# A change to a kernel

A Trainium2 kernel in Tile for eight cores. Each change is traced through the code before it is run; then its result is given, and at the end why.

## The inputs

From the reference program:

~~~python
D_MODEL = 2048
BATCH = 1
SEQ = 512
DEPTH = 1
W_CONV = D_MODEL // 2
CONV_GROUPS = 8
W_MLSTM = D_MODEL - W_CONV
N_HEADS_M = 4
HEAD_DIM_M = W_MLSTM // N_HEADS_M
CONV_WIDTH = 3
CHUNK = 64
D_FF = 5632
LN_EPS = 1e-5
HEAD_NORM_EPS = 1e-6
N_IN = 3 * W_CONV + 4 * W_MLSTM + 2 * N_HEADS_M
kernel_name = "hybrid_shortconv_mlstm_convffn_deepnorm"
_drawn_inputs = setup_float32
def setup_float32(seed: int = 0) -> dict:
    key = jax.random.key(0)
    ks = jax.random.split(key, 16)
    beta = (8 * DEPTH) ** -0.25
    nrm = jax.random.normal
    x = nrm(ks[0], (BATCH, SEQ, D_MODEL), jnp.float32)
    col_scale = jnp.ones((N_IN,), jnp.float32)
    col_scale = col_scale.at[2 * W_CONV:3 * W_CONV].set(beta)
    col_scale = col_scale.at[3 * W_CONV + 2 * W_MLSTM:3 * W_CONV + 3 * W_MLSTM].set(beta)
    w_in = nrm(ks[1], (DEPTH, D_MODEL, N_IN), jnp.float32) * (D_MODEL ** -0.5) * col_scale
    b_i = 0.1 * nrm(ks[2], (DEPTH, N_HEADS_M), jnp.float32)
    b_f = jnp.linspace(3.0, 6.0, N_HEADS_M, dtype=jnp.float32) + 0.1 * nrm(ks[3], (DEPTH, N_HEADS_M), jnp.float32)
    b_gates = jnp.concatenate([b_i, b_f], axis=-1)
    w_sc_conv = nrm(ks[4], (DEPTH, CONV_WIDTH, W_CONV), jnp.float32) * (CONV_WIDTH ** -0.5)
    mh_gain = 1.0 + 0.02 * nrm(ks[5], (DEPTH, W_MLSTM), jnp.float32)
    w_out = nrm(ks[6], (DEPTH, D_MODEL, D_MODEL), jnp.float32) * (D_MODEL ** -0.5) * beta
    ln1_g = 1.0 + 0.02 * nrm(ks[7], (DEPTH, D_MODEL), jnp.float32)
    ln1_b = 0.02 * nrm(ks[8], (DEPTH, D_MODEL), jnp.float32)
    w_up = nrm(ks[9], (DEPTH, D_MODEL, 2 * D_FF), jnp.float32) * (D_MODEL ** -0.5)
    w_ffn_conv = nrm(ks[10], (DEPTH, CONV_WIDTH, 2 * D_FF), jnp.float32) * (CONV_WIDTH ** -0.5)
    b_ffn_conv = 0.02 * nrm(ks[11], (DEPTH, 2 * D_FF), jnp.float32)
    w_down = nrm(ks[12], (DEPTH, D_FF, D_MODEL), jnp.float32) * (D_FF ** -0.5) * beta
    ln2_g = 1.0 + 0.02 * nrm(ks[13], (DEPTH, D_MODEL), jnp.float32)
    ln2_b = 0.02 * nrm(ks[14], (DEPTH, D_MODEL), jnp.float32)
    return {"x": x, "w_in": w_in, "b_gates": b_gates, "w_sc_conv": w_sc_conv,
            "mh_gain": mh_gain, "w_out": w_out, "ln1_g": ln1_g, "ln1_b": ln1_b,
            "w_up": w_up, "w_ffn_conv": w_ffn_conv, "b_ffn_conv": b_ffn_conv,
            "w_down": w_down, "ln2_g": ln2_g, "ln2_b": ln2_b}
def setup_float32(seed=0):
    import zlib
    import numpy as np
    out = dict(_drawn_inputs(seed))
    spreads = {}
    factors = {'mh_gain': 21.367,
     'ln1_g': 2.709,
     'ln1_b': 2.721,
     'b_ffn_conv': 6.774,
     'ln2_g': 7.7,
     'ln2_b': 7.74}
    for name, (base, spread) in spreads.items():
        noise = np.random.default_rng([zlib.crc32(name.encode()), seed]).standard_normal(out[name].shape)
        drawn = base * np.exp(spread * noise) if base else spread * noise
        out[name] = __import__('jax').numpy.asarray(drawn.astype(out[name].dtype))
    for name, factor in factors.items():
        out[name] = (out[name] * factor).astype(out[name].dtype)
    return out
def setup_inputs():
    return {k: jnp.asarray(v).astype(jnp.bfloat16) for k, v in setup_float32(0).items()}
~~~

## The kernel

This version passes the check below. Lines that stand in the diff are not repeated here, as marked.

~~~python
from concourse import bass, mybir
from concourse.libnrt import (
    PhysicalAddress,
    TRN2_NUM_CORES_PER_NODE,
    get_dma_mask_from_physical,
    logical_to_physical_core_id,
)
S = 512
D = 2048
FF = 5632
ALPHA = 2.0 ** 0.25
LN_EPS = 1e-5
HN_EPS = 1e-6
GROUPS = [list(range(8))]
NODE = TRN2_NUM_CORES_PER_NODE
def input_shard_spec():
    c = ("core_a", "core_b", "hbm")
    p = ("hbm", "core_a", "core_b")
    return {
        "x": (None, None, "hbm"),
        "w_in": (None, "hbm", None),
        "w_out": (None, None, p),
        "w_down": (None, None, p),
        "w_sc_conv": (None, None, c),
        "mh_gain": (None, c),
        "ln2_g": (None, p),
        "ln2_b": (None, p),
    }
def _col(r):
    return 4 * (r % 2) + r // 2
def _partners(node_id_4):
    phys = [logical_to_physical_core_id(lg, node_id_4, trn_type="TRN2") for lg in range(NODE)]
    out = {}
    for lg, p in enumerate(phys):
        q = phys[lg ^ 1]
        out[p] = (q, get_dma_mask_from_physical(p, q))
    return out
def kernel(tc, ins, outs):
    nc = tc.nc
    bf = mybir.dt.bfloat16
    f32 = mybir.dt.float32
    A = mybir.ActivationFunctionType
    M = mybir.AluOpType
    E = mybir.EngineType
    ds = bass.ds
    pid = nc.partition_id()
    x, w_in, w_up, w_dn, w_out = ins["x"], ins["w_in"], ins["w_up"], ins["w_down"], ins["w_out"]
    same = _partners(0) == _partners(1)
    ctxs = []
    def enter(c):
        v = c.__enter__()
        ctxs.append(c)
# ... lines 53 to 59 stand in the diff
    wua = P.tile([128, 2, 8, 2, CA], bf, name="wua")
    wub = P.tile([128, 2, 8, 2, 704 - CA], bf, name="wub")
    wuh = P.tile([128, 2, 8, 2, 64], bf, name="wuh")
    zg = [P.tile([128, 8, S], bf, name=f"zg{j}") for j in range(2)]
    prm = P.tile([128, 128], bf, name="prm")
    prb = P.tile([64, 128], bf, name="prb")
    pe_ = P.tile([128, 36], f32, name="pe_")
    pf = P.tile([128, 44], f32, name="pf")
    gb = P.tile([128, 16, 2], bf, name="gb")
    own = P.tile([128, 2, 2], f32, name="own")
    idb = P.tile([128, 128], bf, name="idb")
    idf = P.tile([128, 128], f32, name="idf")
    onesf = P.tile([128, 128], f32, name="onesf")
    triu = P.tile([128, 128], f32, name="triu")
    mhalf = P.tile([128, 4], f32, name="mhalf")
    l2g = P.tile([128, 256], bf, name="l2g")
    l2b = P.tile([128, 256], bf, name="l2b")
    zb = P.tile([128, 2, S], bf, name="zb")
    x1a = P.tile([128, 2, S], bf, name="x1a")
    rbc = P.tile([128, S], f32, name="rbc")
    nbc = P.tile([128, S], f32, name="nbc")
    GB = P.tile([128, 11, 2], f32, name="GB")
    stg = P.tile([128, 8, 8], f32, name="stg")
    junk = P.tile([1, 4], f32, name="junk")
    early_cm = tc.sbuf_pool(name="early", bufs=1)
    EP = early_cm.__enter__()
    w1_cm = tc.sbuf_pool(name="wk1", bufs=2)
    W = w1_cm.__enter__()
    xT = EP.tile([128, 8, S], bf, name="xT")
    wo = EP.tile([128, 16, 256], bf, name="wo")
    ycv = EP.tile([128, 8, S], bf, name="ycv")
    yml = EP.tile([128, 8, S], bf, name="yml")
    sqk = EP.tile([128, 4, S], bf, name="sqk")
    rqk = EP.tile([128, 4, S], bf, name="rqk")
    mqk = EP.tile([128, 4, S], bf, name="mqk")
    sgt = EP.tile([128, 4, 8], f32, name="sgt")
    rgt = EP.tile([128, 4, 8], f32, name="rgt")
    sv = EP.tile([128, 2, S], bf, name="sv")
    rv = EP.tile([128, 2, S], bf, name="rv")
    sx = [EP.tile([128, S], bf, name=f"sx{i}") for i in range(4)]
    rx = [EP.tile([128, S], bf, name=f"rx{i}") for i in range(4)]
    vall = EP.tile([128, 2, 4, 128], bf, name="vall")
    onesb = EP.tile([128, 1], bf, name="onesb")
    win = EP.tile([128, 8, 7, 256], bf, name="win")
    wg = EP.tile([128, 8, 8], bf, name="wg")
    warm = EP.tile([128, S], bf, name="warm")
    head = pid // 2
    par = pid % 2
    enter(tc.manual_schedule())
    nc.vector.memset(warm[:], 0.0)
    wir = w_in[0, :, 0:7168].rearrange("(k p) (j c) -> p k j c", p=128, j=7)
    def load_win(k0, kn, j, e=nc.sync):
        e.dma_start(out=win[:, k0:k0 + kn, j, :], in_=wir[:, k0:k0 + kn, j, ds(head * 256, 256)])
    ahead = nc.scalar.partition_id() // 2
    for k in range(8):
        nc.sync.dma_start_transpose(out=xT[:, k, :], in_=x[0, :, k * 128:(k + 1) * 128])
        nc.scalar.dma_start(out=win[:, k, 3:6, :], in_=wir[:, k, 3:6, ds(ahead * 256, 256)])
    nc.gpsimd.dma_start(out=wg[:], in_=w_in[0, :, 7168:7176].rearrange("(k p) c -> p k c", p=128))
    nc.vector.memset(onesf[:], 1.0)
    nc.gpsimd.affine_select(out=idf[:], in_=onesf[:], pattern=[[1, 128]], compare_op=M.is_equal,
                            fill=0.0, base=0, channel_multiplier=-1)
    nc.gpsimd.affine_select(out=triu[:], in_=onesf[:], pattern=[[1, 128]], compare_op=M.is_ge,
                            fill=0.0, base=0, channel_multiplier=-1)
    bgt = P.tile([128, 8], bf, name="bgt")
    bg = P.tile([128, 2], f32, name="bg")
    nc.gpsimd.dma_start(out=bgt[:], in_=ins["b_gates"][0:1, :].broadcast_to([128, 8]))
    nc.gpsimd.dma_start(out=prb[0:3, :], in_=ins["w_sc_conv"][0])
    nc.gpsimd.dma_start(out=prb[3:4, :], in_=ins["mh_gain"][0:1, :])
    nc.gpsimd.dma_start(out=prb[4:20, :], in_=ins["ln1_g"][0].rearrange("(j c) -> j c", c=128))
    nc.gpsimd.dma_start(out=prb[20:36, :], in_=ins["ln1_b"][0].rearrange("(j c) -> j c", c=128))
    wfc, bfc = ins["w_ffn_conv"], ins["b_ffn_conv"]
    nc.gpsimd.memset(prm[:], 0.0)
    q = nc.gpsimd
    for h, base in ((0, 0), (1, FF)):
        for t in range(3):
            q.dma_start(out=prm[h * 15 + t * 5:h * 15 + t * 5 + 5, :],
                        in_=wfc[0, t, ds(pid * 704 + base, 640)].rearrange("(j c) -> j c", c=128))
        q.dma_start(out=prm[30:33, h * 64:h * 64 + 64], in_=wfc[0, :, ds(pid * 704 + base + 640, 64)])
        q.dma_start(out=prm[33 + 5 * h:38 + 5 * h, :],
                    in_=bfc[0, ds(pid * 704 + base, 640)].rearrange("(j c) -> j c", c=128))
        q.dma_start(out=prm[43:44, h * 64:h * 64 + 64], in_=bfc[0:1, ds(pid * 704 + base + 640, 64)])
    q.dma_start(out=l2g[:], in_=ins["ln2_g"][0:1, :].broadcast_to([128, 256]))
    q.dma_start(out=l2b[:], in_=ins["ln2_b"][0:1, :].broadcast_to([128, 256]))
    nc.vector.memset(mhalf[:], -0.5)
    nc.vector.memset(onesb[:], 1.0)
# ... lines 145 to 154 stand in the diff
    for k in range(0, 16, 2):
        nc.sync.dma_start(out=wo[:, k:k + 2, :], in_=wor[:, k:k + 2, :])
    wur = w_up[0].rearrange("(h r j p) f -> p j r h f", h=2, r=4, j=2, p=128)
    def load_up(t, c0, cn, j, st_):
        for r in range(0, 8, st_):
            for h, base in ((0, 0), (1, FF)):
                src = wur[:, j, r // 2, :, :] if st_ == 2 else wur[:, j, r // 2, r % 2:r % 2 + 1, :]
                nc.sync.dma_start(out=t[:, j, r:r + st_, h, :], in_=src[:, :, ds(pid * 704 + base + c0, cn)])
    load_up(wua, 0, CA, 0, 2)
    load_up(wua, 0, CA, 1, 2)
    load_up(wub, CA, 704 - CA, 0, 1)
    cc_cm = tc.collective(replica_groups=GROUPS,
                          shared_outs=[ycv[:], yml[:], zg[0][:], zg[1][:], stg[:], rgt[:], rqk[:], rv[:], rx[0][:], rx[1][:], rx[2][:], rx[3][:]], sems=12)
    g1t = [mm_tile() for _ in range(6)]
    gp = PT.tile([128, 4, 8], f32, name="tp", tag="tp")
    def p1(i, k):
        j, h = 3 + i // 2, i % 2
        nc.tensor.matmul(g1t[i][:], lhsT=win[:, k, j, h * 128:(h + 1) * 128], rhs=xT[:, k, :], start=(k == 0), stop=(k == 7))
    def p1g(k):
        for b in range(4):
            nc.tensor.matmul(gp[:, b, :], lhsT=xT[:, k, b * 128:(b + 1) * 128], rhs=wg[:, k, :],
                             start=False, stop=(k == 7 and b == 3))
    nc.tensor.matmul(gp[:].rearrange("p b c -> p (b c)"), lhsT=warm[:, 0:128], rhs=warm[:, 0:32], start=True, stop=False)
    KM = 5
    for k in range(KM):
        for i in range(6):
            p1(i, k)
        if k > 0:
            p1g(k - 1)
    for k in range(KM, 8):
        p1(0, k)
    for k in range(KM - 1, 8):
        p1g(k)
    for i in range(1, 6):
        for k in range(KM, 8):
            p1(i, k)
    nc.vector.tensor_copy(sgt[:], gp[:])
    nc.scalar.mul(sqk[:, 0, :], g1t[0][:], 1.0 / 16.0)
    nc.scalar.mul(sqk[:, 1, :], g1t[1][:], 1.0 / 16.0)
# ... lines 194 to 206 stand in the diff
    xdone = W.tile([128, 8], bf, name="xdone", bufs=1)
    nc.gpsimd.tensor_copy(xdone[:], xT[:, :, 0])
    cc = cc_cm.__enter__()
    sems = cc.sems
    npeer = bin(_partners(0)[0][1]).count("1")
    def pair_send(dst_ap, src, sem):
        for arm in tc.SwitchCoreId([E.Pool], n=NODE if same else 4 * NODE):
            dst, mask = _partners(arm.node_id_4 & 1)[arm.pa.phys]
            pa = PhysicalAddress.from_phys(dst)
            cc.remote_dma(dst_ap, src, remote_sem=sem, pid=pa.pnc, routing_id=pa.rid, dma_engine_mask=mask)
        cc.wait_inc(sem, npeer, acquire=[dst_ap])
    xo = W.tile([128, 2, S], bf, name="xo", bufs=1)
    nc.gpsimd.tensor_copy(xo[:], xT[:, ds(head * 2, 2), :])
    pair_send(rgt[:], sgt[:], sems[0])
    gs = W.tile([128, 4, 8], f32, name="gs", bufs=1)
    nc.vector.tensor_copy(bg[:, 0:1], bgt[:, ds(head, 1)])
    nc.vector.tensor_scalar(bg[:, 1:2], bgt[:, ds(head + 4, 1)], -1.0, None, op0=M.mult)
    nc.vector.tensor_tensor(gs[:], sgt[:], rgt[:], op=M.add)
    nc.vector.tensor_copy(sv[:, 1, :], g1t[5][:])
    pair_send(rqk[:], sqk[:], sems[1])
    pair_send(rv[:], sv[:], sems[2])
    sp_ = W.tile([128, 4], f32, name="sp_", bufs=1)
# ... lines 229 to 261 stand in the diff
        nc.gpsimd.tensor_copy(own[:, 0, :], pe_[:, ds(4 + 8 * par + 2 * head, 2)])
        nc.gpsimd.tensor_copy(own[:, 1, :], pe_[:, ds(20 + 8 * par + 2 * head, 2)])
    ch = W.tile([128, S + 2], bf, name="ch", bufs=1)
    nc.gpsimd.memset(ch[:, 0:2], 0.0)
# ... lines 266 to 279 stand in the diff
    for b in range(4):
        n = S - 128 * b
        Dm = W.tile([128, n], f32, name=f"Dm{b}", bufs=1)
        nc.scalar.activation(Dm[:, 0:n], Mb[:, b * 128:S], A.Exp, bias=acol[:, b:b + 1], scale=-1.0)
        nc.gpsimd.affine_select(out=Dm[:, 0:128], in_=Dm[:, 0:128], pattern=[[1, 128]], compare_op=M.is_ge,
                                fill=0.0, base=0, channel_multiplier=-1)
        Dms.append(Dm)
    mx = W.tile([128, 4, 128], f32, name="mx", tag="fa", bufs=3)
# ... lines 288 to 294 stand in the diff
      for b in range(4):
# ... lines 296 to 304 stand in the diff
            for s in range(b + 1):
                nc.tensor.matmul(npz.rearrange("p (h e) -> p h e", h=2), lhsT=ST[s][:, (b - s) * 128:(b - s + 1) * 128],
                                 rhs=vall[:, :, s, :], start=(s == 0), stop=(s == b))
# ... lines 308 to 316 stand in the diff
        st = W.tile([128, n], bf, name=f"st{b}", bufs=1)
        nc.vector.tensor_tensor(st[:, 0:n], spo[b], Dms[b][:, 0:n], op=M.mult)
        ST.append(st)
    for j in range(2):
        nc.gpsimd.tensor_scalar(xg[:, j, :], xo[:, j, :], own[:, 0, j:j + 1], ALPHA, op0=M.mult, op1=M.mult)
    mc = W.tile([128, 4], f32, name="mc", bufs=1)
    nc.vector.tensor_reduce(mc[:], mx[:], axis=mybir.AxisListType.X, op=M.add)
    nc.vector.tensor_tensor(mc[:], nF[:], mc[:], op=M.subtract)
# ... lines 325 to 348 stand in the diff
    nc.vector.reciprocal(dn_[:, 1], dn_[:, 0])
    nc.vector.tensor_tensor(dn_[:, 2], mv[:, :, 1], dn_[:, 1], op=M.mult)
# ... lines 351 to 363 stand in the diff
                                dn_[:, 3, b:b + 1], op0=M.subtract, op1=M.mult)
    htp = PT.tile([128, S], bf, name="tp", tag="tp")
# ... lines 366 to 375 stand in the diff
        for r in range(8):
            nc.tensor.matmul(zp[j][:], lhsT=wo[:, 8 * half + r, j * 128:(j + 1) * 128], rhs=src[:, r, :],
                             start=(half == 0 and r == 0), stop=(half == 1 and r == 7))
    def w_mm(out, i, j, r, rhs, start, stop):
        if i < 10:
            c = (i // 2) * 128
            w = wua[:, j, r, i % 2, c:c + 128] if c < CA else wub[:, j, r, i % 2, c - CA:c - CA + 128]
# ... lines 383 to 398 stand in the diff
    nc.vector.tensor_scalar(hgs[:], htp[:], hg2[:], None, op0=M.mult)
    ymm = W.tile([128, S], bf, name="ymm", bufs=1)
# ... lines 401 to 407 stand in the diff
        if j:
            zmm(1, 0, ycv)
        zmm(j, 1, yml)
        nc.vector.scalar_tensor_tensor(zs[j][:], zp[j][:], own[:, 0, j:j + 1], xg[:, j, :], op0=M.mult, op1=M.add)
        cc.remote_dma_broadcast_einops(zg[j][:], zs[j][:], remote_sem=sems[9 + j], repeat="R p f -> S p R f")
        cc.wait_inc(sems[9 + j], 16, acquire=[zg[j][:]])
        nc.vector.scalar_tensor_tensor(zb[:, j, :], xo[:, j, :], ALPHA, zp[j][:], op0=M.mult, op1=M.add)
# ... lines 415 to 420 stand in the diff
                src = sq[j][:] if o else zb[:, j, :]
                nc.tensor.matmul(stp[:, b, o:o + 1], lhsT=src[:, b * 128:(b + 1) * 128], rhs=onesb[:],
                                 start=(j == 0), stop=(j == 1))
    sts = W.tile([128, 8], f32, name="sts", bufs=1)
# ... lines 425 to 430 stand in the diff
    L_cm = tc.sbuf_pool(name="late", bufs=1)
    L = L_cm.__enter__()
    w2_cm = tc.sbuf_pool(name="wk2", bufs=2)
    W = w2_cm.__enter__()
    hg = [L.tile([128, 8, S], bf, name=f"hg{i}") for i in range(5)]
    wd = L.tile([128, 8, 5, 256], bf, name="wd")
    wdh = L.tile([128, 4, 256], bf, name="wdh")
    hh = L.tile([128, 8, S], bf, name="hh")
    st2g = L.tile([128, 4, 8, 6], f32, name="st2g")
    yog = [L.tile([128, 8, 256], bf, name=f"yog{b}") for b in range(4)]
    cc_cm = tc.collective(replica_groups=GROUPS,
                          shared_outs=[t[:] for t in hg] + [hh[0:64], st2g[:]] + [t[:] for t in yog], sems=14)
    wdr = w_dn[0].rearrange("(r f) c -> f r c", r=8)
    for h in range(2):
        nc.sync.dma_start(out=wdh[64 * h:64 * h + 64], in_=wdr[640:704].rearrange("f (r h) c -> f h r c", h=2)[:, h])
# ... lines 446 to 465 stand in the diff
    tot = W.tile([128, 4, 2], f32, name="tot", bufs=1)
    nc.vector.tensor_reduce(tot[:].rearrange("p b o -> p (b o)"), stg[:].rearrange("p r c -> p c r"),
                            axis=mybir.AxisListType.X, op=M.add)
# ... lines 469 to 493 stand in the diff
    for u in ub:
        nc.gpsimd.memset(u[:, 0:2], 0.0)
    accs = {}
    nbs = {}
    us = {}
    cnt = [0]
    def tap(i):
        return [pf[:, t * 5 + i // 2 + 15 * (i % 2):][:, 0:1] if i < 10 else pf[:, 30 + t:31 + t] for t in range(3)]
    def nbias(i):
        nb = W.tile([128, S], bf, name="nb", bufs=3)
        nc.gpsimd.tensor_scalar(nb[:], nbc[:], GB[:, i, 0:1], GB[:, i, 1:2], op0=M.mult, op1=M.add)
        nbs[i] = nb
    def s1(i):
        tt = W.tile([128, S], bf, name="tt")
        nc.vector.tensor_tensor(tt[:], ups[i][:], rbc[:], op=M.mult)
        u = ub[cnt[0] % 3]
        cnt[0] += 1
        nc.vector.tensor_tensor(u[:, 2:S + 2], tt[:], nbs[i][:], op=M.add)
        bc = pf[:, 33 + 5 * (i % 2) + i // 2:][:, 0:1] if i < 10 else pf[:, 43:44]
        a0 = W.tile([128, S], bf, name="a0")
        nc.scalar.activation(a0[:], u[:, 2:S + 2], A.Identity, scale=tap(i)[2], bias=bc)
        b1 = W.tile([128, S], bf, name="b1")
        nc.scalar.activation(b1[:], u[:, 1:S + 1], A.Copy, scale=tap(i)[1])
        us[i] = (u, a0, b1)
    def s3(i):
        u, a0, b1 = us[i]
        a1 = W.tile([128, S], bf, name="a1")
        nc.vector.tensor_tensor(a1[:], b1[:], a0[:], op=M.add)
        a2 = W.tile([128, S], bf, name="a2", bufs=4)
        nc.vector.scalar_tensor_tensor(a2[:], u[:, 0:S], tap(i)[0], a1[:], op0=M.mult, op1=M.add)
        accs[i] = a2
    sgs = {}
    def g1(i):
        sg = W.tile([128, S], bf, name="sg")
        if i == 10:
            nc.scalar.activation(sg[0:64, :], accs[10][64:128, :], A.Silu)
        else:
            nc.scalar.activation(sg[:], accs[i][:], A.Silu)
        sgs[i] = sg
    def g2(i):
        h = W.tile([128, S], bf, name="h")
        if i == 10:
            nc.vector.tensor_tensor(h[0:64, :], sgs[i][0:64, :], accs[10][0:64, :], op=M.mult)
            cc.remote_dma_broadcast_einops(hh[0:64], h[0:64, :], remote_sem=sems[5], repeat="R p f -> S p R f")
            cc.wait_inc(sems[5], 16, acquire=[hh[0:64]])
            hv = hh[:].rearrange("p (r h) f -> p h r f", h=2)
            nc.sync.dma_start(out=hv[64:128, 0], in_=hv[0:64, 1])
        else:
            jt = i // 2
            nc.vector.tensor_tensor(h[:], sgs[i][:], accs[i - 1][:], op=M.mult)
            cc.remote_dma_broadcast_einops(hg[jt][:], h[:], remote_sem=sems[jt], repeat="R p f -> S p R f")
            cc.wait_inc(sems[jt], 16, acquire=[hg[jt][:]])
    xt = [W.tile([128, S], f32, name=f"xt{j}", bufs=1) for j in range(2)]
    rq = []
    for j in range(2):
        rq += [lambda j=j: nc.gpsimd.tensor_tensor(xt[j][:], zb[:, j, :], rbc[:], op=M.mult),
               lambda j=j: nc.gpsimd.tensor_tensor(xt[j][:], xt[j][:], nbc[:], op=M.add),
               lambda j=j: nc.gpsimd.tensor_scalar(xt[j][:], xt[j][:], own[:, 0, j:j + 1], own[:, 1, j:j + 1], op0=M.mult, op1=M.add),
               lambda j=j: nc.gpsimd.tensor_scalar(x1a[:, j, :], xt[j][:], ALPHA, None, op0=M.mult)]
    for j in range(2):
        nc.vector.tensor_copy(wuh[:, j], wub[:, j, :, :, 640 - CA:704 - CA])
    seq = (1, 0, 3, 2, 10, 5, 4, 7, 6, 9, 8)
    nbias(1)
    nbias(0)
    def tail_(i):
        s3(i)
        if i % 2 or i == 10:
            g1(i)
        elif i % 2 == 0:
            g2(i + 1)
# ... lines 564 to 572 stand in the diff
        s1(i)
        for m_ in {2: (), 3: (4, 5)}.get(n_, (n_ + 2,)):
            if m_ < len(seq):
                nbias(seq[m_])
        if prev is not None and prev != 9:
            tail_(prev)
        if prev == 5:
            g2(10)
        for _ in range(2):
            if n_ >= 3 and rq:
                rq.pop(0)()
        if i == 9:
            tail_(9)
    tail_(8)
    dps = [mm_tile() for _ in range(4)]
    def dn_res(b):
        for j in range(2):
            nc.tensor.matmul(dps[b][:, j * 128:(j + 1) * 128], lhsT=x1a[:, j, b * 128:(b + 1) * 128], rhs=idb[:],
                             start=False, stop=False)
    def dn(b, jt, last=False):
        for r in range(8):
            if jt == 5:
                if r % 2 == 0:
                    nc.tensor.matmul(dps[b][:, 0:256], lhsT=hh[:, r, b * 128:(b + 1) * 128], rhs=wdh[:, r // 2, :],
                                     start=False, stop=False)
            else:
                nc.tensor.matmul(dps[b][:, 0:256], lhsT=hg[jt][:, r, b * 128:(b + 1) * 128], rhs=wd[:, r, jt, :],
                                 start=(jt == 0 and r == 0), stop=(last and r == 7))
    def fin_a(b):
        bs = W.tile([128, 6], f32, name="bs2")
        nc.vector.bn_stats(bs[:], dps[b][:, 0:256])
        cc.remote_dma_broadcast_einops(st2g[:, b], bs[:], remote_sem=sems[6 + b], repeat="R p f -> S p R f")
        cc.wait_inc(sems[6 + b], 16, acquire=[st2g[:, b]])
    def fin_b(b):
        mv = W.tile([128, 2], f32, name="mv2")
        nc.vector.bn_aggr(mv[:], st2g[:, b].rearrange("p r c -> p (r c)"))
        v = W.tile([128, 1], f32, name="v3")
        nc.vector.tensor_scalar(v[:], mv[:, 1:2], LN_EPS, None, op0=M.add)
        nc.gpsimd.tensor_tensor(v[:], v[:], mhalf[:, 0:1], op=M.pow)
        y = W.tile([128, 256], f32, name="yo1")
        nc.vector.scalar_tensor_tensor(y[:], dps[b][:, 0:256], mv[:, 0:1], l2g[:], op0=M.subtract, op1=M.mult)
        yo = W.tile([128, 256], bf, name="yo")
        nc.vector.scalar_tensor_tensor(yo[:], y[:], v[:], l2b[:], op0=M.mult, op1=M.add)
        cc.remote_dma_broadcast_einops(yog[b][:], yo[:], remote_sem=sems[10 + b], repeat="R p f -> S p R f")
        cc.wait_inc(sems[10 + b], 16, acquire=[yog[b][:]])
        for h in range(2):
            nc.sync.dma_start(out=outs[0][0, b * 128:(b + 1) * 128, h * 1024:(h + 1) * 1024].rearrange("p (r c) -> p r c", r=4),
                              in_=yog[b][:, h::2])
    for b in (0, 1):
        dn(b, 0)
        dn_res(b)
        for jt in (5, 1, 2, 3):
            dn(b, jt)
    dn(0, 4, True)
    fin_a(0)
    dn(1, 4, True)
    fin_a(1)
    fin_b(0)
    fin_b(1)
    for b in (2, 3):
        dn(b, 0)
        dn_res(b)
        for jt in (5, 1, 2, 3):
            dn(b, jt)
        dn(b, 4, True)
        fin_a(b)
        fin_b(b)
    cc_cm.__exit__(None, None, None)
    w2_cm.__exit__(None, None, None)
    L_cm.__exit__(None, None, None)
    for c in reversed(ctxs):
        c.__exit__(None, None, None)
~~~

## The check

Each version is built for the chip and then run in the instruction-level simulator with its race detector on. The run must end, and the outputs must be finite and agree with the reference within bounds. A version can fail by a data race, a semaphore race, a deadlock, NaN or inf, wrong values, a read of memory that it has not written, or a refusal by the build. The simulator fills memory that was never written with NaN and refuses most reads of bytes that still belong to an earlier tile. Tile gives a tile its slot at its first write; tiles of one tag take their slots in the order in which the code first writes them, while other ready work may be reordered; a deadlock over slots is found when the kernel is built. The race detector takes semaphore waits and drains, with what follows from them, as order. Queue order serves between TensorE's matmuls and transposes, except in the row-tile case below; on another engine it does not order a compute instruction's write after an earlier compute instruction's read, whatever the distance. It also counts as data races, when nothing orders them, two engines on one PSUM bank and 32-partition quadrant, reads included; two matmuls from different row tiles of one tiling mode into one bank and quadrant; and two Pool instructions in which different Q7 cores both read or both write the same 16 partitions, the cores being counted from each operand's start partition. A wait on an engine's compute instruction covers its earlier compute instructions. Most reads of SBUF or PSUM bytes last written under another tensor's name are refused, padding included.

## Change 1, to the kernel above

~~~diff
--- before.py
+++ after.py
@@ -53,7 +53,8 @@
         return v
     P = enter(tc.sbuf_pool(name="per", bufs=1))
     PS = enter(tc.psum_pool(name="ps", bufs=6))
-    PT = enter(tc.psum_pool(name="pt", bufs=2))
+    PT = enter(tc.psum_pool(name="pt", bufs=1))
+    PG = enter(tc.psum_pool(name="pg", bufs=1))
     def mm_tile():
         return PS.tile([128, 512], f32, name="mm", tag="mm")
     CA = 256
@@ -145,10 +146,17 @@
     nc.vector.memset(junk[:], 0.0)
     nc.scalar.activation(junk[:, 0:1], junk[:, 0:1], A.Softplus)
     nc.vector.tensor_copy(idb[:], idf[:])
+    sel16 = P.tile([16, 8, 128], bf, name="sel16")
+    sel12 = P.tile([12, 4, 128], bf, name="sel12")
+    def idcol(n, c0, m):
+        return idb[0:n, c0:c0 + m].unsqueeze(2).to_broadcast([n, m, 128])
+    nc.vector.tensor_tensor(sel16[:], idcol(16, 0, 8), idcol(16, 8, 8), op=M.add)
+    nc.vector.tensor_tensor(sel12[:], idcol(12, 0, 4), idcol(12, 4, 4), op=M.add)
+    nc.vector.tensor_tensor(sel12[:], sel12[:], idcol(12, 8, 4), op=M.add)
     wt = PS.tile([128, S], f32, name="mm", tag="mm")
     for _ in range(6):
         nc.tensor.matmul(wt[:], lhsT=warm[:, 0:128], rhs=warm[:], start=True, stop=True)
-    for j in (2, 1, 0, 6):
+    for j in (6, 2, 1, 0):
         for k in range(0, 8, 2):
             load_win(k, 2, j)
     wor = w_out[0].rearrange("(k p) c -> p k c", p=128)
@@ -194,13 +202,13 @@
     nc.vector.tensor_copy(sqk[:, 2, :], g1t[2][:])
     nc.vector.tensor_copy(sqk[:, 3, :], g1t[3][:])
     nc.scalar.copy(sv[:, 0, :], g1t[4][:])
-    def proj(j, i, mine, mids={}, t=None):
+    def proj(j, i, mine, mids={}, t=None, more=False):
         t = t or mm_tile()
         for k in range(8):
             if k in mids:
                 mids[k]()
             off = par * 128 if mine else (1 - par) * 128
-            nc.tensor.matmul(t[:], lhsT=win[:, k, j, ds(off, 128)], rhs=xT[:, k, :], start=(k == 0), stop=(k == 7))
+            nc.tensor.matmul(t[:], lhsT=win[:, k, j, ds(off, 128)], rhs=xT[:, k, :], start=(k == 0), stop=(k == 7 and not more))
         if not mine:
             nc.scalar.copy(sx[i][:], t[:])
         return t
@@ -229,33 +237,41 @@
     pre = W.tile([128, 4], f32, name="pre", bufs=1)
     acol = W.tile([128, 4], f32, name="acol", bufs=1)
     nF = W.tile([128, 4], f32, name="nF", bufs=1)
-    dga = W.tile([128, 4, 128], f32, name="dga", bufs=1)
+    a3 = W.tile([128, 3, 4], bf, name="a3", bufs=1)
+    a3T = W.tile([12, 128], bf, name="a3T", bufs=1)
+    ar = W.tile([128, 4], f32, name="ar", bufs=1)
     Mb = W.tile([128, S], f32, name="Mb", bufs=1)
     nc.scalar.activation(sp_[:], gs[:, :, ds(head + 4, 1)].rearrange("p b o -> p (b o)"), A.Softplus, scale=-1.0, bias=bg[:, 1:2])
     nc.scalar.activation(junk[:, 0:1], junk[:, 0:1], A.Exp)
     nc.vector.memset(pre[:, 0:1], 0.0)
     nc.vector.tensor_tensor_scan(pre[:, 1:4], sp_[:, 0:3], sp_[:, 0:3], 0.0, op0=M.add, op1=M.bypass)
-    Fp = PT.tile([128, 4], f32, name="tp", tag="tp")
-    vtp = PT.tile([128, 2, S], bf, name="tp", tag="tp")
     vT = W.tile([128, 2, S], bf, name="vT", bufs=1)
+    def mid_T():
+        tp = PT.tile([12, 128], bf, name="tp", tag="tp")
+        nc.tensor.transpose(tp[:], a3[:].rearrange("p t b -> p (t b)"), idb[:])
+        nc.scalar.copy(a3T[:], tp[:])
     def mid_F():
+        Fp = PT.tile([128, 4], f32, name="tp", tag="tp")
         nc.tensor.matmul(Fp[:], lhsT=triu[:], rhs=sp_[:], start=True, stop=False)
         nc.tensor.matmul(Fp[:], lhsT=onesf[:], rhs=pre[:], start=False, stop=True)
         nc.vector.scalar_tensor_tensor(acol[:], gs[:, :, ds(head, 1)].rearrange("p b o -> p (b o)"), bg[:, 0:1], Fp[:],
                                        op0=M.add, op1=M.add)
-        for b in range(4):
-            nc.vector.tensor_scalar(dga[:, b, :], idf[:], acol[:, b:b + 1], None, op0=M.mult)
         nc.vector.tensor_copy(nF[:], Fp[:])
+        nc.vector.tensor_copy(a3[:, 0], acol[:])
+        nc.vector.tensor_tensor(ar[:], acol[:], a3[:, 0], op=M.subtract)
+        nc.vector.tensor_copy(a3[:, 1], ar[:])
+        nc.vector.tensor_tensor(a3[:, 2], ar[:], a3[:, 1], op=M.subtract)
         nc.vector.tensor_tensor(mqk[:], sqk[:], rqk[:], op=M.add)
         nc.vector.tensor_tensor(vT[:, 0:1], sv[:, ds(par, 1)], rv[:, ds(par, 1)], op=M.add)
         nc.vector.tensor_tensor(vT[:, 1:2], sv[:, ds(1 - par, 1)], rv[:, ds(1 - par, 1)], op=M.add)
     def mid_v():
+        vtp = PT.tile([128, 2, S], bf, name="tp", tag="tp")
         for h in range(2):
             for b in range(4):
                 nc.tensor.transpose(vtp[:, h, b * 128:(b + 1) * 128], vT[:, h, b * 128:(b + 1) * 128], idb[:])
         nc.vector.tensor_copy(vall[:], vtp[:].rearrange("p h (b e) -> p h b e", b=4))
-    ptp = PT.tile([128, 36], bf, name="tp", tag="tp")
     def mid_p():
+        ptp = PT.tile([128, 36], bf, name="tp", tag="tp")
         nc.tensor.transpose(ptp[:], prb[0:36, :], idb[0:36, 0:36])
         nc.scalar.copy(pe_[:], ptp[:])
         nc.gpsimd.tensor_copy(gb[:].rearrange("p k two -> p two k"), pe_[:, 4:36].rearrange("p (two k) -> p two k", two=2))
@@ -266,14 +282,14 @@
     chs = W.tile([128, S], bf, name="chs", bufs=1)
     proj(6, 3, False)
     pair_send(rx[3][:], sx[3][:], sems[7])
-    proj(2, 0, False, {0: mid_F, 4: mid_p})
+    proj(2, 0, False, {0: mid_F})
     cht = mm_tile()
     abp = mm_tile()
     def mid_ab():
         for b in range(4):
-            nc.tensor.matmul(abp[:, b * 128:(b + 1) * 128], lhsT=onesf[:], rhs=dga[:, b, :], start=True, stop=True)
-        nc.vector.tensor_tensor_scan(Mb[:], abp[:], dga[:].rearrange("p b c -> p (b c)"), 0.0, op0=M.max, op1=M.bypass)
-    chp = proj(2, 0, True, {2: mid_ab}, cht)
+            nc.tensor.matmul(abp[:, b * 128:(b + 1) * 128], lhsT=sel12[:, b, :], rhs=a3T[:], start=True, stop=True)
+        nc.vector.tensor_tensor_scan(Mb[:], abp[:], abp[:], 0.0, op0=M.max, op1=M.bypass)
+    chp = proj(2, 0, True, {0: mid_T, 3: mid_ab, 6: mid_p}, cht)
     pair_send(rx[0][:], sx[0][:], sems[3])
     nc.vector.tensor_tensor(chs[:], chp[:], rx[0][:], op=M.add)
     Dms = []
@@ -288,7 +304,7 @@
     emn = W.tile([128, 4], f32, name="emn", bufs=1)
     nc.gpsimd.tensor_tensor(mx[:], Mb[:].rearrange("p (b c) -> p b c", b=4), idf[:].unsqueeze(1).to_broadcast([128, 4, 128]), op=M.mult)
     xg = W.tile([128, 2, S], f32, name="xg", bufs=1)
-    cct = [mm_tile(), mm_tile()]
+    ccx = mm_tile()
     sps = [mm_tile(), mm_tile(), mm_tile()]
     spo = [sps[0][:, 0:512], sps[1][:, 0:384], sps[2][:, 0:256], sps[2][:, 256:384]]
     def mid_sc():
@@ -296,9 +312,9 @@
         for h in range(2):
             nc.tensor.matmul(spo[b], lhsT=mqk[:, 2 + h, b * 128:(b + 1) * 128], rhs=mqk[:, h, b * 128:S], start=(h == 0), stop=(h == 1))
     hn = W.tile([128, 4, 128], bf, name="hn", bufs=1)
-    dnp = PT.tile([128, 4], f32, name="tp", tag="tp")
     mv = W.tile([128, 4, 2], f32, name="mv", bufs=1)
-    nps = []
+    cco = mm_tile()
+    nps = [mm_tile(), mm_tile()]
     def mid_num():
         for b in range(4):
             npz = nps[b // 2][:, (b % 2) * 256:(b % 2) * 256 + 256]
@@ -308,9 +324,13 @@
             for s in range(b + 1):
                 nc.tensor.matmul(dnp[:, b:b + 1], lhsT=ST[s][:, (b - s) * 128:(b - s + 1) * 128], rhs=onesb[:],
                                  start=(s == 0), stop=(s == b))
-    proj(1, 1, False, {0: mid_v, 4: mid_sc}, cct[0])
-    ccp = proj(1, 1, True, {}, cct[1])
+    proj(1, 1, False, {0: mid_v, 4: mid_sc}, ccx)
     pair_send(rx[1][:], sx[1][:], sems[4])
+    def bn_():
+        for b in range(4):
+            bs = W.tile([128, 6], f32, name="bs")
+            nc.vector.bn_stats(bs[:], nps[b // 2][:, (b % 2) * 256:(b % 2) * 256 + 256])
+            nc.vector.bn_aggr(mv[:, b, :], bs[:])
     ST = []
     for b in range(4):
         n = S - 128 * b
@@ -325,24 +345,20 @@
     nc.scalar.activation(emn[:], mc[:], A.Exp)
     hg2 = W.tile([128, 1], f32, name="hg2", bufs=1)
     nc.vector.tensor_scalar(hg2[:], pe_[:, 3:4], 0.5, None, op0=M.mult)
+    dnp = PT.tile([128, 4], f32, name="tp", tag="tp")
+    ccp = proj(1, 1, True, {4: mid_num}, cco)
+    bn_()
     chc = W.tile([128, S], bf, name="chc", bufs=1)
     nc.vector.tensor_tensor(chc[:], ccp[:], rx[1][:], op=M.add)
     nc.vector.tensor_tensor(ch[:, 2:S + 2], chc[:], chs[:], op=M.mult)
     t0 = W.tile([128, S], f32, name="t0", tag="fa", bufs=3)
     t1 = W.tile([128, S], f32, name="t1", tag="fa", bufs=3)
-    nc.scalar.activation(t0[:], ch[:, 2:S + 2], A.Copy, scale=pe_[:, 2:3])
-    nc.vector.scalar_tensor_tensor(t1[:], ch[:, 1:S + 1], pe_[:, 1:2], t0[:], op0=M.mult, op1=M.add)
-    nc.vector.scalar_tensor_tensor(t0[:], ch[:, 0:S], pe_[:, 0:1], t1[:], op0=M.mult, op1=M.add)
     cbt = [mm_tile(), mm_tile()]
     ot = mm_tile()
-    nps += [mm_tile(), mm_tile()]
-    proj(0, 2, False, {4: mid_num}, cbt[0])
-    cbp = proj(0, 2, True, {}, cbt[1])
+    nc.scalar.activation(t0[:], ch[:, 2:S + 2], A.Copy, scale=pe_[:, 2:3])
+    proj(0, 2, False, {}, cbt[0])
+    cbp = proj(0, 2, True, {}, cbt[1], True)
     pair_send(rx[2][:], sx[2][:], sems[5])
-    for b in range(4):
-        bs = W.tile([128, 6], f32, name="bs")
-        nc.vector.bn_stats(bs[:], nps[b // 2][:, (b % 2) * 256:(b % 2) * 256 + 256])
-        nc.vector.bn_aggr(mv[:, b, :], bs[:])
     dn_ = W.tile([128, 4, 4], f32, name="dn", bufs=1)
     nc.vector.scalar_tensor_tensor(dn_[:, 1], dnp[:], -1.0, emn[:], op0=M.mult, op1=M.max)
     nc.vector.tensor_tensor(dn_[:, 0], dnp[:], dn_[:, 1], op=M.max)
@@ -351,13 +367,17 @@
     nc.vector.tensor_tensor(dn_[:, 2], dn_[:, 2], dn_[:, 1], op=M.mult)
     nc.vector.tensor_scalar(dn_[:, 2], dn_[:, 2], HN_EPS, None, op0=M.add)
     nc.gpsimd.tensor_tensor(dn_[:, 3], dn_[:, 2], mhalf[:], op=M.pow)
+    tb = W.tile([128, S], bf, name="tb", bufs=1)
+    nc.vector.scalar_tensor_tensor(t1[:], ch[:, 1:S + 1], pe_[:, 1:2], t0[:], op0=M.mult, op1=M.add)
+    nc.vector.scalar_tensor_tensor(tb[:], ch[:, 0:S], pe_[:, 0:1], t1[:], op0=M.mult, op1=M.add)
     ymine = W.tile([128, S], bf, name="ymine", bufs=1)
-    cbs = W.tile([128, S], f32, name="cbs", bufs=1)
-    nc.vector.tensor_tensor(cbs[:], cbp[:], rx[2][:], op=M.add)
-    nc.vector.tensor_tensor(ymine[:], cbs[:], t0[:], op=M.mult)
-    cc.remote_dma_broadcast_einops(ycv[:], ymine[:], remote_sem=sems[6], repeat="R p f -> S p R f")
-    cc.wait_inc(sems[6], 16, acquire=[ycv[:]])
-    op_ = proj(6, 3, True, {}, ot)
+    def mid_cb():
+        nc.tensor.matmul(cbp[:], lhsT=idb[:], rhs=rx[2][:], start=False, stop=True)
+        nc.vector.tensor_tensor(ymine[:], cbp[:], tb[:], op=M.mult)
+        cc.remote_dma_broadcast_einops(ycv[:], ymine[:], remote_sem=sems[6], repeat="R p f -> S p R f")
+        cc.wait_inc(sems[6], 16, acquire=[ycv[:]])
+    op_ = proj(6, 3, True, {6: mid_cb}, ot, True)
+    nc.tensor.matmul(op_[:], lhsT=idb[:], rhs=rx[3][:], start=False, stop=True)
     nc.vector.tensor_tensor(dn_[:, 3], dn_[:, 3], dn_[:, 1], op=M.mult)
     for b in range(4):
         nc.vector.tensor_scalar(hn[:, b, :], nps[b // 2][:, (b % 2) * 256:(b % 2) * 256 + 128], mv[:, b, 0:1],
@@ -366,10 +386,8 @@
     def mid_h():
         for b in range(4):
             nc.tensor.transpose(htp[:, b * 128:(b + 1) * 128], hn[:, b, :], idb[:])
-    os_ = W.tile([128, S], f32, name="os_", bufs=1)
-    nc.vector.tensor_tensor(os_[:], op_[:], rx[3][:], op=M.add)
     th = W.tile([128, S], f32, name="th", tag="fa", bufs=3)
-    nc.scalar.activation(th[:], os_[:], A.Tanh, scale=0.5)
+    nc.scalar.activation(th[:], op_[:], A.Tanh, scale=0.5)
     nc.scalar.activation(junk[:, 1:2], junk[:, 1:2], A.Silu)
     zp = [mm_tile(), mm_tile()]
     def zmm(j, half, src):
@@ -383,16 +401,19 @@
             nc.tensor.matmul(out, lhsT=w, rhs=rhs, start=start, stop=stop)
         else:
             nc.tensor.matmul(out, lhsT=wuh[:, j, r].rearrange("p h c -> p (h c)"), rhs=rhs, start=start, stop=stop)
-    gbp = PS.tile([128, 11, 2], f32, name="mm", tag="mm")
+    gbp = PG.tile([128, 11, 2], f32, name="gbp")
     gbw = mm_tile()
     def gb_mm(i, js=(0, 1)):
         for j in js:
             for r in range(8):
-                w_mm(gbp[:, i, :], i, j, r, gb[:, 2 * _col(r) + j, :], j == 0 and r == 0, j == 1 and r == 7)
+                w_mm(gbp[:, i, :], i, j, r, gb[:, 2 * _col(r) + j, :], j == js[0] and r == 0, j == js[-1] and r == 7)
     mid_h()
     for i in range(4):
         gb_mm(i)
-    for _ in range(4):
+    for i in range(4, 10):
+        gb_mm(i, (0,))
+    nc.scalar.copy(GB[:, 0:10, :], gbp[:, 0:10, :])
+    for _ in range(2):
         nc.tensor.matmul(gbw[:], lhsT=xT[:, 0, 0:128], rhs=xT[:, 1, :], start=True, stop=True)
     zmm(0, 0, ycv)
     hgs = W.tile([128, S], f32, name="hgs", tag="fa", bufs=3)
@@ -401,7 +422,6 @@
     nc.vector.scalar_tensor_tensor(ymm[:], th[:], 1.0, hgs[:], op0=M.add, op1=M.mult)
     cc.remote_dma_broadcast_einops(yml[:], ymm[:], remote_sem=sems[8], repeat="R p f -> S p R f")
     cc.wait_inc(sems[8], 16, acquire=[yml[:]])
-    stp = PT.tile([128, 4, 2], f32, name="tp", tag="tp")
     zs = [W.tile([128, S], bf, name=f"zs{j}", bufs=1) for j in range(2)]
     sq = [W.tile([128, S], bf, name=f"sq{j}", bufs=1) for j in range(2)]
     for j in range(2):
@@ -415,6 +435,20 @@
         nc.scalar.activation(sq[j][:], zb[:, j, :], A.Square)
     nc.vector.memset(wub[:, 1, 0, :, 0:1], 0.0)
     load_up(wub, CA, 704 - CA, 1, 1)
+    ups = {}
+    gq = [(gi, j, r) for gi in (10, 5, 4, 7, 6, 9, 8) for j in range(0 if gi == 10 else 1, 2) for r in range(8)]
+    def up_mm(i, js=(0, 1), ng=0):
+        for j in js:
+            for r in range(8):
+                w_mm(ups[i][:], i, j, r, zg[j][:, r, :], j == 0 and r == 0, j == 1 and r == 7)
+                for _ in range(ng):
+                    if gq:
+                        gi, gj, gr = gq.pop(0)
+                        w_mm(gbp[:, gi, :], gi, gj, gr, gb[:, 2 * _col(gr) + gj, :], gr == 0 and (gi < 10 or gj == 0), gr == 7 and gj == 1)
+    for i in (1, 0):
+        ups[i] = mm_tile()
+        up_mm(i, (0,))
+    stp = PT.tile([128, 4, 2], f32, name="tp", tag="tp")
     for b in range(4):
         for o in range(2):
             for j in range(2):
@@ -425,6 +459,9 @@
     nc.vector.tensor_copy(sts[:], stp[:].rearrange("p b o -> p (b o)"))
     cc.remote_dma_broadcast_einops(stg[:], sts[:], remote_sem=sems[11], repeat="R p f -> S p R f")
     cc.wait_inc(sems[11], 16, acquire=[stg[:]])
+    for i in (3, 2):
+        ups[i] = mm_tile()
+        up_mm(i, (0,))
     cc_cm.__exit__(None, None, None)
     w1_cm.__exit__(None, None, None)
     early_cm.__exit__(None, None, None)
@@ -446,20 +483,6 @@
     for j in range(5):
         for r in range(0, 8, 4):
             nc.sync.dma_start(out=wd[:, r:r + 4, j, :], in_=wdr[j * 128:(j + 1) * 128, r:r + 4])
-    ups = {}
-    gq = [(gi, j, r) for gi in (10, 5, 4, 7, 6, 9, 8) for j in range(2) for r in range(8)]
-    def up_mm(i, js=(0, 1), ng=0):
-        for j in js:
-            for r in range(8):
-                w_mm(ups[i][:], i, j, r, zg[j][:, r, :], j == 0 and r == 0, j == 1 and r == 7)
-                for _ in range(ng):
-                    if gq:
-                        gi, gj, gr = gq.pop(0)
-                        w_mm(gbp[:, gi, :], gi, gj, gr, gb[:, 2 * _col(gr) + gj, :], gj == 0 and gr == 0, gj == 1 and gr == 7)
-    for i in (1, 0, 3, 2):
-        ups[i] = mm_tile()
-        up_mm(i, (0,))
-    nc.scalar.copy(GB[:, 0:4, :], gbp[:, 0:4, :])
     ptq = PT.tile([128, 44], bf, name="tp", tag="tp")
     nc.tensor.transpose(ptq[:], prm[0:44, :], idb[0:44, 0:44])
     nc.scalar.copy(pf[:], ptq[:])
@@ -469,25 +492,31 @@
     mu = W.tile([128, 4], f32, name="mu", bufs=1)
     v1 = W.tile([128, 4], f32, name="v1", bufs=1)
     v2 = W.tile([128, 4], f32, name="v2", bufs=1)
-    rs = W.tile([128, 4, 2], f32, name="rs", bufs=1)
+    rs = W.tile([128, 2, 4], f32, name="rs", bufs=1)
     nc.vector.tensor_scalar(mu[:], tot[:, :, 0], 1.0 / D, None, op0=M.mult)
     nc.vector.tensor_tensor(v1[:], mu[:], mu[:], op=M.mult)
     nc.vector.scalar_tensor_tensor(v2[:], tot[:, :, 1], 1.0 / D, v1[:], op0=M.mult, op1=M.subtract)
     nc.vector.tensor_scalar(v2[:], v2[:], 0.0, LN_EPS, op0=M.max, op1=M.add)
-    nc.gpsimd.tensor_tensor(rs[:, :, 0], v2[:], mhalf[:], op=M.pow)
-    nc.vector.scalar_tensor_tensor(rs[:, :, 1], mu[:], -1.0, rs[:, :, 0], op0=M.mult, op1=M.mult)
-    dgs = {}
-    for o in range(2):
-        for b in range(4):
-            dg = W.tile([128, 128], f32, name="dg", bufs=8)
-            nc.vector.tensor_scalar(dg[:], idf[:], rs[:, b, o:o + 1], None, op0=M.mult)
-            dgs[b, o] = dg
+    nc.gpsimd.tensor_tensor(rs[:, 0], v2[:], mhalf[:], op=M.pow)
+    nc.vector.scalar_tensor_tensor(rs[:, 1], mu[:], -1.0, rs[:, 0], op0=M.mult, op1=M.mult)
+    r2 = W.tile([128, 2, 8], bf, name="r2", bufs=1)
+    r2T = W.tile([16, 128], bf, name="r2T", bufs=1)
+    rsf = rs[:].rearrange("p o b -> p (o b)")
+    nc.vector.tensor_copy(r2[:, 0], rsf)
+    nc.vector.tensor_tensor(r2[:, 1], rsf, r2[:, 0], op=M.subtract)
     up_mm(1, (1,))
-    for o, t in ((0, rbc), (1, nbc)):
+    tpr = PT.tile([16, 128], bf, name="tp", tag="tp")
+    nc.tensor.transpose(tpr[:], r2[:].rearrange("p t c -> p (t c)"), idb[:])
+    nc.scalar.copy(r2T[:], tpr[:])
+    def bcast(o, t):
         bp = PT.tile([128, S], f32, name="tp", tag="tp")
         for b in range(4):
-            nc.tensor.matmul(bp[:, b * 128:(b + 1) * 128], lhsT=onesf[:], rhs=dgs[b, o][:], start=True, stop=True)
+            nc.tensor.matmul(bp[:, b * 128:(b + 1) * 128], lhsT=sel16[:, o * 4 + b, :], rhs=r2T[:], start=True, stop=True)
         nc.scalar.copy(t[:], bp[:])
+    up_mm(0, (1,), 3)
+    bcast(0, rbc)
+    up_mm(3, (1,), 3)
+    bcast(1, nbc)
     cc = cc_cm.__enter__()
     sems = cc.sems
     ub = [L.tile([128, S + 2], bf, name=f"u{i}") for i in range(3)]
@@ -564,9 +593,11 @@
     for n_, i in enumerate(seq):
         prev = seq[n_ - 1] if n_ else None
         if 0 < n_ < 4:
-            up_mm(i, (1,), 5)
             if n_ == 3:
-                nc.scalar.copy(GB[:, 4:11, :], gbp[:, 4:11, :])
+                up_mm(i, (1,), 3)
+            if n_ == 3:
+                nc.vector.tensor_tensor(GB[:, 4:10, :], GB[:, 4:10, :], gbp[:, 4:10, :], op=M.add)
+                nc.scalar.copy(GB[:, 10, :], gbp[:, 10, :])
         elif n_ >= 4:
             ups[i] = mm_tile()
             up_mm(i)
~~~

### Trace

1. Hunks in order.
   - Pools: `PT` goes from 2 to 1 bank and the new `PG` takes 1; `PS` keeps 6.
   - `sel16` and `sel12` are built from `idb`; `load_win` takes j=6 first.
   - `proj` gains `more`, which holds back `stop`.
   - Gates: `dga` gives way to `a3`, `a3T` and `ar`; `Fp`, `vtp` and `ptp` move into their mids.
   - `abp` becomes a selector matmul, and the scan takes `abp` twice.
   - `cct` splits into `ccx` and `cco`; `nps` is made earlier; `dnp` and `bn_` move.
   - The conv taps move and give `tb`; `cbs` and `os_` become identity matmuls into `cbp` and `op_`.
   - `gbp` moves to `PG`; its j=0 half for rows 4 to 9 goes early and is copied to `GB`.
   - `ups`, `gq` and `up_mm` move before the statistics; `gq` drops j=0 for gi<10.
   - `rs` is relaid; `r2`, `r2T` and `bcast` replace `dg`; `up_mm(0, (1,), 3)` and `up_mm(3, (1,), 3)` move ahead of `cc_cm.__enter__()`.
   - For 0 < n_ < 4 the final loop keeps only `up_mm(i, (1,), 3)` at n_=3, and `GB[:, 4:10]` is summed.

2. PSUM banks: 6 + 1 + 1 = 8 of 8. The one "tp" slot is first written in the order gp, Fp, tp (mid_T), ptp, vtp, dnp, htp, stp, ptq, tpr, bp, bp. Each predecessor's reader is coded before the next first write: `sgt` for gp, `nF` for Fp, `a3T`, `pe_`, `vall`, then `dn_[:, 0]` for dnp before `mid_h()`, and `hgs` for htp before stp. No cycle appears here.

3. The "mm" tag with 6 slots. At proj(1,1,True) the first writes are cco and then both nps at k=4; ccx is read by `sx[1]`, the sps by `st`. During proj(0,2) and proj(6,3) the live tiles are nps0, nps1, cbt0, cbt1 and ot, which is 5. Later zp0 and zp1 with ups 1, 0, 3, 2 make 6, and gbw has no reader to hold it. At n_=4, ups[10] needs a slot, and zp0 and zp1 were last read before the statistics. Slots suffice.

4. Selectors. Row p of `sel16[:, m, :]` is idb[p,m] + idb[p,8+m], so it picks rows m and m+8 of `r2T`. The transpose of `r2` puts t*8 + o*4 + b on rows, and `sel16[:, o * 4 + b, :]` therefore sums high and low parts. `sel12` picks rows b, b+4, b+8 of `a3T`, the three parts of `acol`. K is 16 and 12 on both operands, and bf16 transposes go to bf16 tiles of even count. The values agree.

5. `nc.vector.tensor_tensor_scan(Mb[:], abp[:], abp[:], 0.0, op0=M.max, op1=M.bypass)`: are two PSUM inputs a fault? The Trainium skill's PSUM page says a VectorE instruction given two PSUM tensor inputs reads the second as zeros, with no error. The earlier line passed `sp_[:, 0:3]` twice with `op1=M.bypass`, where the second input cannot enter the sum, and bypass drops it here too. Values do not suffer; whether a builder check rejects the form is not shown.

6. `more`: `proj(0, 2, True, {}, cbt[1], True)` ends without stop, then `mid_cb` adds `idb` times `rx[2]` with start=False. The bank of `cbp` holds only that group, so its bits stay set; the intervening `ot` start is in another bank. `op_` and `rx[3]` follow the same way. `rx[2]` and `rx[3]` carry the acquire of their `pair_send`, coded earlier. The sums are right.

7. Moved taps: `t1` reads `ch` and `t0`, and `tb` reads `ch` and `t1`, all written earlier, and `ymine` reads `tb` later inside `mid_cb`. `own` and `pe_` come from `mid_p` at k=6 of proj(2,0,True), before `hg2` and `xg`. Nothing is early.

8. `gbp` arithmetic. `gb_mm(i, (0,))` for i=4..9 starts at j=0, r=0 and stops at r=7, then `GB[:, 0:10, :]` is copied. Later, gi<10 has j=1 only, with start at gr=0, so those columns are overwritten with the j=1 half and added into `GB`. For gi=10 start falls on gj=0, gr=0 only. Groups follow one another in order, so a start's bank-wide clearing hits only finished groups. `gq` holds 16 + 6*8 = 64 items; pops are 24 + 24 + 24 = 72, so it is empty before `GB[:, 4:10]` is read. The sum closes.

9. Who writes the weights that `gq` reads? The first 16 items have gi=10. `w_mm` with i=10 takes its else branch, `lhsT=wuh[:, j, r].rearrange("p h c -> p (h c)")`. Under the new order `up_mm(0, (1,), 3)` pops three items per r: r=0 pops (10,0,0), (10,0,1), (10,0,2); r=5 pops (10,1,7) first; r=7 ends at item 24, (5,1,7). So all 16 reads of `wuh` from `gq` are issued in that call.

10. Where is `wuh` written? The sole writer is `nc.vector.tensor_copy(wuh[:, j], wub[:, j, :, :, 640 - CA:704 - CA])`. It stands after `cc = cc_cm.__enter__()`, the `ub` memsets, the helper definitions and the `rq` list, just before `seq`. The diff does not move it; the hunk at 469 ends at the `ub` line and the next begins in the final loop. Could an unprinted line write it? Every gap is stated to stand in the diff, and no diff line writes `wuh`.

11. Before the change, the first pop of `gq` was in the final loop at n_=1, after this copy; `up_mm(1, (1,))` used ng=0. Now the first two popping calls precede it. Dependencies are drawn from code order: the copy becomes a write after those reads, and no edge makes the reads wait for data. `wuh` belongs to `P`, allocated once, with no earlier contents, and a tile gets its slot only at its first write. The read is therefore of a tile that has no written bytes, on every schedule.

12. Remaining places. gi=5 reads `wub[:, 1]` at c=256, loaded by `load_up(wub, CA, 704 - CA, 1, 1)` ahead of it in code. `up_mm(i, (0,))` for 1, 0, 3, 2 reads `zg[0]`, whose wait on `sems[9]` precedes. Seq trips n_=1 and 2 run no matmuls and use banks already finished. Nothing earlier fails with certainty.

13. Forecast: the certain fault is the gi=10 matmuls reading `wuh` ahead of its only write. It should surface as a read of memory never written, in the build or in the simulator. A refusal over the two-PSUM scan is possible but unsupported; NaN in `GB[:, 10]` would only follow from the same read.

Verdict before the run: it reads memory that it has not written, or goes out of bounds (chance of passing: 3 in 100).

### Result

The version was refused by the build.

~~~text
AssertionError: tensor_tensor_scan: data0 and data1 cannot both be in PSUM
~~~

## Trying a fix

The message names `tensor_tensor_scan` with `data0` and `data1` both in PSUM. In `mid_ab`, change 1 deletes `dga` and passes `abp[:]` twice; `abp` is an `mm_tile()`, so both are in PSUM. The other printed scan takes `sp_` from SBUF. With `op1=M.bypass` the second operand never enters the result, so it needs only a written SBUF tile of 512 columns. `warm` is such a tile, zeroed at the start, and costs no copy or space. Step 11's fault is real too, hidden behind this refusal: `up_mm(0, (1,), 3)` makes 16 reads of `wuh` before its only write. That copy has to stand after the last `load_up` of `wub` and before this call; behind `r2` it does both.

~~~diff
--- before.py
+++ after.py
@@ -289,5 +289,5 @@
         for b in range(4):
             nc.tensor.matmul(abp[:, b * 128:(b + 1) * 128], lhsT=sel12[:, b, :], rhs=a3T[:], start=True, stop=True)
-        nc.vector.tensor_tensor_scan(Mb[:], abp[:], abp[:], 0.0, op0=M.max, op1=M.bypass)
+        nc.vector.tensor_tensor_scan(Mb[:], abp[:], warm[:], 0.0, op0=M.max, op1=M.bypass)
     chp = proj(2, 0, True, {0: mid_T, 3: mid_ab, 6: mid_p}, cht)
     pair_send(rx[0][:], sx[0][:], sems[3])
@@ -505,4 +505,6 @@
     nc.vector.tensor_copy(r2[:, 0], rsf)
     nc.vector.tensor_tensor(r2[:, 1], rsf, r2[:, 0], op=M.subtract)
+    for j in range(2):
+        nc.vector.tensor_copy(wuh[:, j], wub[:, j, :, :, 640 - CA:704 - CA])
     up_mm(1, (1,))
     tpr = PT.tile([16, 128], bf, name="tp", tag="tp")
@@ -580,6 +582,4 @@
                lambda j=j: nc.gpsimd.tensor_scalar(xt[j][:], xt[j][:], own[:, 0, j:j + 1], own[:, 1, j:j + 1], op0=M.mult, op1=M.add),
                lambda j=j: nc.gpsimd.tensor_scalar(x1a[:, j, :], xt[j][:], ALPHA, None, op0=M.mult)]
-    for j in range(2):
-        nc.vector.tensor_copy(wuh[:, j], wub[:, j, :, :, 640 - CA:704 - CA])
     seq = (1, 0, 3, 2, 10, 5, 4, 7, 6, 9, 8)
     nbias(1)
~~~

The scan now has one PSUM and one SBUF input, both of 512 columns, and bypass keeps the running maximum. The `wuh` copy follows both loads of `wub` and precedes every matmul that reads it; no tile is added, so the space total stays. The remaining risks are a dtype rule for the scan, since `abp` is fp32 and `warm` bf16, and another fault of this large change that the build refusal kept hidden. Chance of passing: 77 in 100.

The patched version passed the check.

The pass confirms that the two edits together clear the build refusal and leave no fault that the check finds; the patched version was not run on a chip. The mixed fp32 and bf16 scan was accepted. Neither edit was tested alone, so the run does not prove that the `wuh` move was needed. The patch cures the fault for the check and gives up no part of the change; the gi=10 matmuls now wait for the copies.

## Why change 1 failed

The rule that decides concerns where the operands live: the builder refuses a `tensor_tensor_scan` whose two data inputs are both in PSUM, whether or not `op1=M.bypass` leaves one of them unused. It agrees with the Trainium skill's PSUM page, which allows a VectorE instruction at most one tensor input from PSUM. Before the change, data1 was `dga[:].rearrange("p b c -> p (b c)")`, an SBUF tile.

On a chip. The build refuses this version, so no program exists and nothing reaches a chip.

The trace in hindsight. Step 5 had the cause in hand. It quoted the scan and the rule of one PSUM tensor input, then closed on values: "bypass drops it here too", and left the builder's check as "not shown". That an unused operand leaves the values right does not make it legal. The precedent it leaned on, `sp_[:, 0:3]` twice, is an SBUF tile, so it says nothing of two PSUM inputs.

Step 13 then named that refusal "possible but unsupported", and step 12's "Nothing earlier fails with certainty" is false, since the refusal comes first. The forecast and the verdict, a read of memory never written, therefore named the wrong failure.

Steps 9 to 11 hold as code reading. The patched version does not have that order of `wuh`. The refused version never reached a run, so how it would have failed there is not shown.

To carry over. When a change replaces an operand of a VectorE instruction, check which memory each tensor input now lies in: two PSUM inputs are refused for `tensor_tensor_scan` even where `bypass` ignores one.
